# A change to a kernel

A Trainium2 kernel in raw Bass. Each change is traced through the code before it is run; then its result is given, and at the end why.

## The inputs

From the reference program:

~~~python
D_MODEL = 1024
BATCH = 1
SEQ = 256
DEPTH = 1
HEAD_DIM = 64
Q_BLOCK = 128
N_BRANCH = 4
BRANCH_WIDTH = 256
MOBA_HEADS = 4
MOBA_BLOCK = 256
MOBA_TOPK = 3
DIFF_HEADS = 4
DIFF_QK_DIM = 32
DIFF_V_DIM = 2 * DIFF_QK_DIM
SB_HEADS = 4
SWA_Q_HEADS = 4
SWA_KV_HEADS = 2
SWA_WINDOW = 128
REL_BUCKETS = 32
REL_MAX_DIST = 128
N_BIAS_HEADS = MOBA_HEADS + DIFF_HEADS + SWA_Q_HEADS
N_GROUPS = 4
EXPERTS_PER_GROUP = 8
N_EXPERTS = N_GROUPS * EXPERTS_PER_GROUP
EXPERT_TOPK = 2
D_EXPERT = 512
MOE_BLOCK = 128
NORM_EPS = 1e-6
MOBA_COLS = 3 * MOBA_HEADS * HEAD_DIM
DIFF_COLS = DIFF_HEADS * (4 * DIFF_QK_DIM + DIFF_V_DIM)
SB_COLS = 3 * SB_HEADS * HEAD_DIM
SWA_COLS = (SWA_Q_HEADS + 2 * SWA_KV_HEADS) * HEAD_DIM
IN_COLS = MOBA_COLS + DIFF_COLS + SB_COLS + SWA_COLS
kernel_name = "hybrid_gated_moba_diff_stickbreak_swa_hmoe"
_drawn_inputs = setup_inputs
def setup_inputs(seed: int = 0) -> dict:
    key = jax.random.key(seed)
    ks = jax.random.split(key, 24)
    def nrm(k, shape, scale):
        return jax.random.normal(k, shape, jnp.float32) * scale
    return {
        "x": nrm(ks[0], (BATCH, SEQ, D_MODEL), 1.0),
        "rel_bias": nrm(ks[1], (REL_BUCKETS, N_BIAS_HEADS), 0.5),
        "g_mix": 1.0 + nrm(ks[2], (DEPTH, D_MODEL), 0.02),
        "w_in": nrm(ks[3], (DEPTH, D_MODEL, IN_COLS), D_MODEL ** -0.5),
        "diff_lq1": nrm(ks[4], (DEPTH, DIFF_QK_DIM), 0.1),
        "diff_lk1": nrm(ks[5], (DEPTH, DIFF_QK_DIM), 0.1),
        "diff_lq2": nrm(ks[6], (DEPTH, DIFF_QK_DIM), 0.1),
        "diff_lk2": nrm(ks[7], (DEPTH, DIFF_QK_DIM), 0.1),
        "diff_subln": 1.0 + nrm(ks[8], (DEPTH, DIFF_V_DIM), 0.02),
        "swa_sinks": nrm(ks[9], (DEPTH, SWA_Q_HEADS), 1.0),
        "w_gate": nrm(ks[10], (DEPTH, N_BRANCH, D_MODEL, D_MODEL), D_MODEL ** -0.5),
        "w_br": nrm(ks[11], (DEPTH, N_BRANCH, BRANCH_WIDTH, D_MODEL), BRANCH_WIDTH ** -0.5),
        "w_o": nrm(ks[12], (DEPTH, D_MODEL, D_MODEL), D_MODEL ** -0.5),
        "g_ffn": 1.0 + nrm(ks[13], (DEPTH, D_MODEL), 0.02),
        "w_route_group": nrm(ks[14], (DEPTH, D_MODEL, N_GROUPS), D_MODEL ** -0.5),
        "b_route_group": nrm(ks[15], (DEPTH, N_GROUPS), 0.01),
        "w_route_expert": nrm(ks[16], (DEPTH, D_MODEL, N_EXPERTS), D_MODEL ** -0.5),
        "b_route_expert": nrm(ks[17], (DEPTH, N_EXPERTS), 0.01),
        "w1": nrm(ks[18], (DEPTH, N_EXPERTS, D_MODEL, D_EXPERT), D_MODEL ** -0.5),
        "w3": nrm(ks[19], (DEPTH, N_EXPERTS, D_MODEL, D_EXPERT), D_MODEL ** -0.5),
        "w2": nrm(ks[20], (DEPTH, N_EXPERTS, D_EXPERT, D_MODEL), D_EXPERT ** -0.5),
        "g_final": 1.0 + nrm(ks[21], (D_MODEL,), 0.02),
    }
def setup_inputs(seed=0):
    import zlib
    import numpy as np
    out = dict(_drawn_inputs(seed))
    spreads = {}
    factors = {'diff_subln': 9.782,
     'swa_sinks': 45.652,
     'b_route_group': 64.0,
     'b_route_expert': 4.767,
     'g_final': 7.523,
     'g_ffn': 3.242}
    for name, (base, spread) in spreads.items():
        noise = np.random.default_rng([zlib.crc32(name.encode()), seed]).standard_normal(out[name].shape)
        drawn = base * np.exp(spread * noise) if base else spread * noise
        out[name] = jnp.asarray(drawn.astype(out[name].dtype))
    for name, factor in factors.items():
        out[name] = (out[name] * factor).astype(out[name].dtype)
    return out
~~~

## The kernel

This version passes the check below. Parts that the changes do not touch are left out, as marked.

~~~python
from contextlib import ExitStack
# ... lines 2 to 7 stand in the diff
AX = mybir.AxisListType.X
P = 128
TOK = 256
NT = TOK // P
D = 1024
KD = D // P
HD = 64
EPS = 1e-6
BANK = 512
NEG = 1.0e30
C_ID, C_GE, C_LT, C_ONE, C_SLOT, C_IOTA, C_DIAG = 0, 128, 256, 384, 512, 576, 608
C_EPS, C_UNIT, C_W = 992, 993, 994
CAP = 64
NG, EPG = 4, 8
NE = NG * EPG
DE = 512
CE = DE // P
# ... lines 25 to 31 stand in the diff
LOOPS = 4
MAP = 3 * P
TILE_COLS = [(0, P), (P, MAP)]
A_, B_, C_BR, D_ = range(4)
QK = dict(Aq=0, Ak=2, Bq1=4, Bq2=5, Bk1=6, Bk2=7, Cq=8, Ck=10, Dq=12, Dk=14)
V_AT = [0, 256, 512, 768]
LAM_INIT = 0.2
def projection_blocks():
    s64, s32 = HD ** -0.5, 32 ** -0.5
    out = []
    out += [(0, 128 * i, "T", i, (-s64 if i < 2 else 1.0)) for i in range(4)]
    out += [(1, 0, "V", (A_, t), 1.0) for t in range(NT)]
    out += [(1, 256, "T", 4, -s32), (1, 384, "T", 5, -s32)]
    out += [(2, 0, "T", 6, 1.0), (2, 128, "T", 7, 1.0)]
    out += [(2, 256, "V", (B_, t), 1.0) for t in range(NT)]
# ... lines 47 to 53 stand in the diff
    ends = [max(i for i, b in enumerate(blocks) if b[0] == u) + 1 for u in range(6)]
    stream = [("in", u, 0) for u in range(6)] + [("gate", 0, 0), ("gate", 0, 1)]
    for b in range(1, 4):
# ... lines 57 to 65 stand in the diff
            size = 4
            for n in shape[1:]:
                size *= n
            if offset is None:
                offset = at[0]
                at[0] += (size + 31) // 32 * 32
            return nc.alloc_sbuf_tensor_at(name, list(shape), dt, offset=offset)
        sem = lambda name: ctx.enter_context(nc.semaphore(name))
        bank = [ctx.enter_context(nc.psum_tensor(f"bank{i}", [P, BANK], F32)) for i in range(8)]
# ... lines 75 to 81 stand in the diff
        gmix = place("gmix", [P, KD])
        gffn = place("gffn", [P, KD])
        sub = place("sub", [P, HD])
        sinks = place("sinks", [P, 4])
        nsink = place("nsink", [P, 4])
        lqk = place("lqk", [P, 2, 2, 32])
        lam = place("lam", [P, 8])
        ss = place("ss", [P, 2])
        rs = place("rs", [P, 2])
        nm = place("nm", [P, 2, 2, 2])
        lsum = place("lsum", [P, 2, 2, 2])
        esink = place("esink", [P, 2, 2])
# ... lines 94 to 105 stand in the diff
        bmask = place("bmask", [12, MAP], offset=shared + 7168 + 64 + 1536)
        dvec = place("dvec", [12, MAP], offset=shared + 7168 + 64 + 3072)
        at[0] = ring_at
        qk = place("qk", [P, 16, TOK])
        bias = place("bias", [P, 12, TOK])
        prob0 = place("prob0", [P, 2, MAP])
        prob = (prob0, prob1)
        assert at[0] <= ring_at + 8 * UNIT
        at[0] = shared
        xT = place("xT", [P, KD, P])
# ... lines 116 to 124 left out
        eg = place("eg", [P, NT, NG])
# ... lines 126 to 131 left out
        asg = place("asg", [P, NT, NE])
        gate = place("gate", [P, NT, NE])
# ... lines 134 to 138 left out
        assert at[0] <= ring_at
        dram_vec = nc.dram_tensor("dram_vec", (12, MAP), F32, kind="Internal").ap()
        ident = cst[:, C_ID:C_ID + P]
        at_or_after = cst[:, C_GE:C_GE + P]
        before = cst[:, C_LT:C_LT + P]
        ones = cst[:, C_ONE:C_ONE + P]
        slot_no = cst[:, C_SLOT:C_SLOT + CAP]
# ... lines 146 to 156 stand in the diff
        main, over = moe_sems("moe"), moe_sems("over")
        s_over_unit = [sem(f"s_over_unit{i}") for i in range(PAIR_UNITS)]
        s_over_slot = sem("s_over_slot")
        def arrived(eng, unit):
            eng.wait_ge(s_unit[unit % RING1], 16 * (unit // RING1 + 1))
        def slot_of(n):
            return (n + FIRST) % RING
        def unit_value(n, i=0):
            k = slot_of(n)
            first = (k - FIRST) % RING
            return i * (16 * PAIR_UNITS * STEP // RING) + 16 * (slot_uses[k] + (n - first) // RING + 1)
# ... lines 168 to 171 left out
        def expert_source(r, expert):
            w = (a["w1"], a["w3"], a["w2"])[r // 2]
            e = expert + r % 2
            rows = CE if r >= 4 else KD
# ... lines 176 to 180 left out
        def _(sp):
            for t in range(NT):
                sp.dma_start(x[:, t, :], a["x"][0, t * P:(t + 1) * P, :]).then_inc(s_x[t], 16)
            sp.dma_start(cst[:], a["constants"]).then_inc(s["cst"], 16)
            sp.dma_start(gmix[:], a["g_mix"][0].rearrange("(p k) -> p k", k=KD)).then_inc(s["small"], 16)
            sp.dma_start(relb[:], a["rel_bias"]).then_inc(s["small"], 16)
            sp.dma_start(onehot[:], a["bucket_onehot"]).then_inc(s["small"], 16)
            sp.dma_start(bmask[:], a["bias_mask"]).then_inc(s["small"], 16)
            for i, n in enumerate(("diff_lq1", "diff_lk1", "diff_lq2", "diff_lk2")):
                sp.dma_start(lqk[:, i // 2, i % 2, :], a[n][0].partition_broadcast(P)).then_inc(s["small"], 16)
            sp.dma_start(sub[:], a["diff_subln"][0].partition_broadcast(P)).then_inc(s["small"], 16)
            sp.dma_start(sinks[:], a["swa_sinks"][0].partition_broadcast(P)).then_inc(s["small"], 16)
            def released(u):
                kind, i, n = stream[u]
                if kind == "in":
                    sp.wait_ge(s["proj"], ends[i])
                elif kind == "gate":
                    sp.wait_ge(s["gate"], 4 * i + 2 * n + 2)
# ... lines 199 to 205 stand in the diff
                if u >= RING1:
                    released(u - RING1)
                dst = units[u % RING1]
# ... lines 209 to 215 stand in the diff
                elif kind == "br":
                    src = a["w_br"][0, i].rearrange("(c p) n -> p c n", p=P)
                    dst = dst[:, 0:2 * D].rearrange("p (c n) -> p c n", c=2)
                else:
                    src = w_o[:, :, BANK * i:BANK * (i + 1)]
                    dst = dst[:].rearrange("p (k n) -> p k n", k=KD)
                sp.dma_start(dst, src).then_inc(s_unit[u % RING1], 16)
            def load_expert_unit(n, i=0, loop=False):
                if n < RING and not loop:
# ... lines 225 to 230 stand in the diff
                    sp.wait_ge(*free_of(n - RING, i))
                p, r = divmod(n, PAIR_UNITS)
                sp.dma_start(unit_view(slot_of(n), r), expert_source(r, (i * STEP + p) * 2)).then_inc(s_unit[slot_of(n)], 16)
            head = 2 * PAIR_UNITS
            for n in range(head):
                load_expert_unit(n)
            span = STEP * PAIR_UNITS
            with sp.Fori(0, LOOPS) as i:
# ... lines 239 to 242 left out
            sp.wait_ge(s["flag"], 1)
            crowded = sp.value_load(flag[0:1, 0:1])
            with sp.If(crowded > CAP):
                sp.wait_ge(main["Y"], 2 * PAIRS)
                with sp.Fori(0, BLOCKS - 1) as b:
                    with sp.Fori(0, PAIRS) as p:
                        sp.wait_ge(over["comb"], b * PAIRS + p + 1)
                        for r in range(PAIR_UNITS):
                            sp.dma_start(unit_view(r, r), expert_source(r, p * 2)).then_inc(s_over_unit[r], 16)
                sp.wait_ge(over["comb"], (BLOCKS - 1) * PAIRS + 1)
            sp.wait_ge(main["comb"], PAIRS)
            for t in range(NT):
                sp.wait_ge(s["fx"], t + 1)
                sp.dma_start(out[0, t * P:(t + 1) * P, :], x[:, t, :]).then_inc(s["stored"], 16)
            sp.wait_ge(s["stored"], 16 * NT)
        @block.gpsimd
        def _(pool):
            pool.wait_ge(s["dvec"], 1)
# ... lines 261 to 266 stand in the diff
        def _(act):
            chain = [0]
            def link(ins):
                chain[0] += 1
                ins.then_inc(s["chain_a"], 1)
                act.wait_ge(s["chain_a"], chain[0])
            act.dma_start(gffn[:], a["g_ffn"][0].rearrange("(p k) -> p k", k=KD)).then_inc(s["wr"], 16)
            act.dma_start(wr[:, :, 0:NG], a["w_route_group"][0].rearrange("(p k) n -> p k n", k=KD)).then_inc(s["wr"], 16)
            act.dma_start(wr[:, :, NG:], a["w_route_expert"][0].rearrange("(p k) n -> p k n", k=KD)).then_inc(s["wr"], 16)
            act.dma_start(rbias[:, 0:NG], a["b_route_group"][0].partition_broadcast(P)).then_inc(s["wr"], 16)
            act.dma_start(rbias[:, NG:], a["b_route_expert"][0].partition_broadcast(P)).then_inc(s["wr"], 16)
            def root(n, src, scale, dst, done):
                act.wait_ge(s["sums"], n)
                nc.scalar.activation(dst, src, ACT.Sqrt, bias=eps, scale=scale).then_inc(done, 1)
# ... lines 281 to 288 stand in the diff
                if kind in "TK":
                    return qk[:, to, :], src, scale
# ... lines 291 to 300 stand in the diff
                pr = prob[par]
                if b == D_:
                    act.wait_ge(s["norm"], h + 1)
                    for t in range(NT):
                        nc.scalar.activation(esink[:, par, t:t + 1], sinks[:, h:h + 1], ACT.Exp,
# ... lines 306 to 308 left out
                if b == C_BR:
                    link(nc.scalar.activation(pr[:, 1, :], pr[:, 0, :], ACT.Abs))
                    link(nc.scalar.activation(pr[:, 1, :], pr[:, 1, :], ACT.Exp, scale=-1.0))
                    return
                for mp in range(2 if b == B_ else 1):
                    for t, (c0, c1) in enumerate(TILE_COLS):
                        last = nc.scalar.activation(pr[:, mp, c0:c1], pr[:, mp, c0:c1], ACT.Exp, scale=-1.0,
                                                    bias=nm[:, par, mp, t:t + 1], accum_out=lsum[:, par, mp, t:t + 1])
                last.then_inc(s["maps"] if b == B_ else s["probs"], 1)
            def keys_on_rows(st):
                if st >= 1:
                    act.wait_ge(s["pv"], st)
                if st // 4 == C_BR:
                    act.wait_ge(s["dd"], st % 4 + 1)
                    nc.scalar.activation(pT[:], prob[st % 2][:, 0, :], ACT.Exp).then_inc(s["pt"], 1)
                else:
                    act.wait_ge(s["ptps"], st + 1)
                    nc.scalar.activation(pT[:], bank[2][:, 0:MAP], ACT.Copy).then_inc(s["pt"], 1)
            exponentials(0)
            for st in range(16):
# ... lines 329 to 331 left out
                    keys_on_rows(st)
                if ahead:
                    exponentials(ahead)
                if b == C_BR:
                    keys_on_rows(st)
# ... lines 337 to 342 stand in the diff
                    act.wait_ge(s["mrg"], 4 * (b - 1) + h + 1)
                nc.scalar.activation(sig[:, t, n * BANK:(n + 1) * BANK], bank[4 + st % 2][:], ACT.Tanh,
                                     scale=0.5).then_inc(s["tanh"], 1)
                if st == 7:
# ... lines 347 to 356 stand in the diff
            nc.scalar.activation(eg[:], ge[:], ACT.Exp).then_inc(s["e2"], 1)
            act.wait_ge(s["eg"], 2)
            nc.scalar.activation(m[:, 6, :], m[:, 5, :], ACT.Exp).then_inc(s["e2"], 1)
            def experts(z, p, first=False):
# ... lines 361 to 367 left out
                nc.scalar.activation(hidT[:].rearrange("p c q -> p (c q)"), bank[4][:], ACT.Copy).then_inc(z["hT"], 1)
# ... lines 369 to 371 left out
                nc.scalar.activation(y[:, 0:BANK], bank[6][:], ACT.Copy).then_inc(z["y0"], 1)
# ... lines 373 to 391 left out
        def _(dve):
# ... lines 393 to 397 left out
            def squares(t, junk):
                nc.vector.tensor_tensor_reduce(out=junk, in0=x[:, t, :], in1=x[:, t, :], scale=1.0, scalar=0.0,
                                               op0=ALU.mult, op1=ALU.add, accum_out=ss[:, t:t + 1]).then_inc(s["sums"], 1)
            def normalise(t, n, done):
                dve.wait_ge(s["rms"], n)
                link(nc.vector.reciprocal(rs[:, t:t + 1], rs[:, t:t + 1]))
                nc.vector.tensor_scalar(hk[:, t, :, :], x[:, t, :].rearrange("p (q k) -> p k q", k=KD),
                                        rs[:, t:t + 1], None, ALU.mult).then_inc(done, 1)
            def scaled(dst, src, g, done):
                nc.vector.tensor_tensor(dst, src, g.unsqueeze(2).broadcast_to([P, 2, TOK]), ALU.mult).then_inc(done, 1)
            for t in range(NT):
                dve.wait_ge(s_x[t], 16)
                squares(t, hk[:, t].rearrange("p k q -> p (k q)"))
            for t in range(NT):
                normalise(t, t + 1, s["hk"])
            dve.wait_ge(s["small"], 16 * 10)
# ... lines 414 to 422 stand in the diff
            link(nc.vector.tensor_scalar(nsink[:], sinks[:], -1.0, None, ALU.mult))
            dve.wait_ge(s["lame"], 1)
            link(nc.vector.tensor_tensor(lam[:, 4:5], lam[:, 3:4], lam[:, 2:3], ALU.subtract))
            link(nc.vector.tensor_scalar(lam[:, 5:6], lam[:, 4:5], -LAM_INIT, None, ALU.add))
            neg_lam = lam[:, 5:6]
            def block_out(i):
                unit, col, kind, to, scale = blocks[i]
                src = bank[i % 8][:, 0:TOK]
                if kind in "TK":
                    return qk[:, to, :], src, scale
# ... lines 433 to 442 stand in the diff
                    keys = bias[:, table, 127::-1] if t == 0 else bias[:, table, 255::-1]
                    last = nc.vector.tensor_tensor_reduce(out=prob[par][:, mp, c0:c1], in0=src[:, c0:c1], in1=keys,
                                                          scale=1.0, scalar=4.0 * NEG, op0=ALU.add, op1=ALU.min,
                                                          accum_out=nm[:, par, mp, t:t + 1])
                return last
            def front(st):
# ... lines 449 to 451 left out
                if st >= 2:
                    dve.wait_ge(s["pt"], st - 1)
# ... lines 454 to 456 left out
                elif b == C_BR:
# ... lines 458 to 484 left out
            def log_weights(st):
                pr = prob[st % 2]
                dve.wait_ge(s["ptps"], st + 1)
                nc.vector.tensor_tensor(pr[:, 0, :], pr[:, 0, :], bank[2][:, 0:MAP], ALU.subtract).then_inc(s["dd"], 1)
            def head_output(st):
                b, h = divmod(st, 4)
                par = st % 2
                if b in (A_, D_):
# ... lines 493 to 496 left out
                    dve.wait_ge(s["pv"], st + 1)
# ... lines 498 to 500 left out
                else:
                    dve.wait_ge(s["pv"], st + 1)
                    last = nc.vector.tensor_copy(o[:, :, h * HD:(h + 1) * HD],
                                                 bank[3][:, 0:P].rearrange("p (t d) -> p t d", t=NT))
                last.then_inc(s["oev"], 1)
            def head_norms():
                heads = o[:].rearrange("p t (h d) -> p (t h) d", d=HD)
                dve.wait_ge(s["oev"], 8)
# ... lines 509 to 511 left out
                nc.vector.tensor_reduce(rms, sq, AX, ALU.add).then_inc(s["bsq"], 1)
                dve.wait_ge(s["brms"], 1)
                link(nc.vector.reciprocal(rms, rms))
                link(nc.vector.tensor_tensor(heads, heads, rms.unsqueeze(2).broadcast_to([P, 8, HD]), ALU.mult))
                nc.vector.tensor_tensor(heads, heads, sub[:].unsqueeze(1).broadcast_to([P, 8, HD]),
                                        ALU.mult).then_inc(s["ob"], 1)
            def turned(b):
                dve.wait_ge(s["oTps"], b + 1)
                if b >= 1:
                    dve.wait_ge(s["br"], 4 * b)
                nc.vector.tensor_copy(oT[:].rearrange("p c t -> p (c t)"), bank[7][:]).then_inc(s["oTs"], 1)
            def merge(b, j):
# ... lines 524 to 526 left out
                dve.wait_ge(s["br"], 4 * b + j + 1)
                dve.wait_ge(s["tanh"], 4 * b + j + 1)
                to = merged[:, t, cols] if b == 0 else chunk
                gated = nc.vector.scalar_tensor_tensor(out=to, in0=chunk, scalar=1.0, in1=bank[6 + j % 2][:],
                                                       op0=ALU.add, op1=ALU.mult)
                if b == 0:
                    gated.then_inc(s["mrg"], 1)
                else:
                    link(gated)
                    nc.vector.tensor_tensor(merged[:, t, cols], merged[:, t, cols], chunk, ALU.add).then_inc(s["mrg"], 1)
            front(0)
            for st in range(16):
# ... lines 539 to 549 left out
                    softplus(ahead)
                head_output(st)
                if b >= 1:
                    merge(b - 1, h)
                if ahead and ahead // 4 == C_BR and ahead != 8:
# ... lines 555 to 570 stand in the diff
            for t in range(NT):
                normalise(t, NT + t + 1, s["hk2"])
# ... lines 573 to 579 stand in the diff
            t32 = lambda ap: ap.unsqueeze(2).broadcast_to([P, NT, NE])
            iota = lambda n: cst[:, C_IOTA:C_IOTA + n].unsqueeze(1).broadcast_to([P, NT, n])
            dve.wait_ge(s["lg_ps"], 1)
            link(V.tensor_tensor(lg[:], bank[4][:, 0:NT * (NG + NE)].rearrange("p (t n) -> p t n", t=NT),
                                 rbias[:].unsqueeze(1).broadcast_to([P, NT, NG + NE]), ALU.add))
            link(V.tensor_reduce(m[:, 0, :], lg[:, :, 0:NG], AX, ALU.max))
            V.tensor_tensor(ge[:], lg[:, :, 0:NG], t4(m[:, 0, :]), ALU.subtract).then_inc(s["eg"], 1)
            dve.wait_ge(s["eg"], 1)
            link(V.tensor_scalar(cg[:], ge[:], 0.0, -float(NE), ALU.is_equal, ALU.mult))
# ... lines 589 to 591 left out
            dve.wait_ge(s["e2"], 1)
            link(V.tensor_reduce(m[:, 2, :], eg[:], AX, ALU.add))
            link(V.reciprocal(m[:, 2, :], m[:, 2, :]))
            link(V.tensor_scalar(ohg[:], ohg[:], -1.0, NEG, ALU.add, ALU.mult))
# ... lines 596 to 609 left out
            V.tensor_tensor(asg[:], oh1[:], oh2[:], ALU.add).then_inc(s["asg"], 1)
            V.tensor_tensor(m[:, 5, :], m[:, 4, :], m[:, 3, :], ALU.subtract).then_inc(s["eg"], 1)
            dve.wait_ge(s["e2"], 2)
# ... lines 613 to 633 left out
            def weighted(z, p, pair, first=False):
# ... lines 635 to 637 left out
                V.tensor_tensor(pickw[:].rearrange("p t (g s) -> p t g s", g=2),
                                pick[:].rearrange("p t (g s) -> p t g s", g=2),
                                gate[:, :, bass.ds(2 * pair, 2)].unsqueeze(3).broadcast_to([P, NT, 2, CAP]),
                                ALU.mult).then_inc(z["Pw"], 1)
            def gathered(z, p, first=False):
                for half in range(2):
                    dve.wait_ge(z["gat"], 2 * p + half + 1)
                    if not first:
                        dve.wait_ge(z["B"], p)
                    V.tensor_tensor(xT[:, 4 * half:4 * half + 4, :],
                                    bank[6 + half][:].rearrange("p (k q) -> p k q", k=4),
                                    gffn[:, 4 * half:4 * half + 4].unsqueeze(2).broadcast_to([P, 4, P]),
                                    ALU.mult).then_inc(z["xT"], 1)
            def hidden(z, p, first=False):
# ... lines 652 to 655 left out
                V.tensor_tensor(hid[:], sg[:].rearrange("p (q c) -> p c q", c=CE),
                                bank[5][:].rearrange("p (q c) -> p c q", c=CE), ALU.mult).then_inc(z["hid"], 1)
            def outputs(z, p, first=False):
# ... lines 659 to 661 left out
                V.tensor_copy(pickT[:].rearrange("p t q -> p (t q)"), bank[5][:, 0:TOK]).then_inc(z["ST"], 1)
                dve.wait_ge(z["Y"], 2 * p + 2)
                V.tensor_copy(y[:, BANK:], bank[7][:]).then_inc(z["y1"], 1)
# ... lines 665 to 704 left out
            for t in range(NT):
                dve.wait_ge(s["rms"], 2 * NT + t + 1)
                link(V.reciprocal(rs[:, t:t + 1], rs[:, t:t + 1]))
                V.scalar_tensor_tensor(out=x[:, t, :], in0=x[:, t, :], scalar=rs[:, t:t + 1], in1=gfin[:],
                                       op0=ALU.mult, op1=ALU.mult).then_inc(s["fx"], 1)
        @block.tensor
        def _(pe):
            mm = nc.tensor.matmul
            def transpose_rows(src, done):
                for j in range(4):
                    for kk in range(2):
                        for t in range(NT):
                            c = kk * TOK + t * P
                            last = nc.tensor.transpose(bank[j][:, c:c + P], src(t, 2 * j + kk), ident)
                    last.then_inc(done, 1)
            pe.wait_ge(s["small"], 16 * 10)
            mm(bank[7][0:12, 0:MAP], relb[:], onehot[:], start=True, stop=True).then_inc(s["tr1"], 1)
# ... lines 722 to 750 stand in the diff
            pe.wait_ge(s["projD"], nb // 2)
            def qk_rows(b, h):
                half = slice((h % 2) * HD, (h % 2) * HD + HD)
                if b == A_:
                    return [(QK["Aq"] + h // 2, QK["Ak"] + h // 2, half)]
                if b == B_:
                    rows = slice(32 * h, 32 * h + 32)
                    return [(QK["Bq1"], QK["Bk1"], rows), (QK["Bq2"], QK["Bk2"], rows)]
                if b == C_BR:
                    return [(QK["Cq"] + h // 2, QK["Ck"] + h // 2, half)]
                return [(QK["Dq"] + h // 2, QK["Dk"] + h // 2, half)]
            def scores(st):
# ... lines 763 to 766 left out
                for i, (qb, kb, r) in enumerate(maps):
                    dst = bank[i if b == B_ else st % 2]
                    if b == C_BR:
                        mm(dst[:, 0:TOK], qk[r, kb, 0:P], qk[r, qb, :], start=True, stop=True)
                        last = mm(dst[:, TOK:MAP], qk[r, kb, P:TOK], qk[r, qb, P:TOK], start=True, stop=True)
                    else:
                        mm(dst[:, 0:P], qk[r, qb, 0:P], qk[r, kb, 0:P], start=True, stop=True)
                        last = mm(dst[:, P:MAP], qk[r, qb, P:TOK], qk[r, kb, :], start=True, stop=True)
                last.then_inc(s["scores"], 1)
# ... lines 776 to 790 stand in the diff
                pe.wait_ge(s["probs"], st + 1)
                if st >= 1:
                    pe.wait_ge(s["pt"], st)
                if st // 4 == C_BR:
                    mm(bank[2][:, 0:MAP], at_or_after, prob[st % 2][:, 1, :], start=True, stop=False, skip_group_check=True)
                    last = mm(bank[2][:, P:TOK], ones, prob[st % 2][:, 1, TOK:MAP], start=False, stop=True,
# ... lines 797 to 801 left out
                last.then_inc(s["ptps"], 1)
            def values(st):
                b, h = divmod(st, 4)
                pe.wait_ge(s["pt"], st + 1)
                if st >= 1:
                    pe.wait_ge(s["oev"], st)
# ... lines 808 to 810 left out
                mm(bank[3][:, HD:2 * HD], pT[:, TOK:MAP], vv[:, 1, c:c + HD], start=False, stop=True).then_inc(s["pv"], 1)
            def turn(b):
                if b == B_:
                    pe.wait_ge(s["ob"], 1)
                pe.wait_ge(s["oev"], 4 * b + 4)
                if b >= 1:
                    pe.wait_ge(s["mrg"], 4 * b)
# ... lines 818 to 821 left out
                last.then_inc(s["oTps"], 1)
            def branch(b, j):
                n, t = divmod(j, 2)
                unit = where[("br", b, 0)]
                w = units[unit % RING1][:, 0:2 * D].rearrange("p (c n) -> p c n", c=2)
                arrived(pe, unit)
                pe.wait_ge(s["oTs"], b + 1)
                if 4 * b + j >= 2:
                    pe.wait_ge(s["mrg"], 4 * b + j - 1)
# ... lines 831 to 833 left out
                last.then_inc(s["br"], 1)
# ... lines 835 to 844 left out
                values(st)
                if b >= 1:
                    branch(b - 1, h)
            turn(3)
            for j in range(4):
# ... lines 850 to 866 stand in the diff
            pe.wait_ge(s["h2T"], 4)
            pe.wait_ge(s["wr"], 16 * 5)
# ... lines 869 to 875 stand in the diff
            mm(bank[5][:, 0:NE], before, asg[:, 0, :], start=True, stop=True)
            mm(bank[5][:, NE:2 * NE], ones, asg[:, 0, :], start=True, stop=False)
            mm(bank[5][:, NE:2 * NE], before, asg[:, 1, :], start=False, stop=True)
            mm(bank[5][:, 2 * NE:3 * NE], ones, asg[:, 0, :], start=True, stop=False)
            mm(bank[5][:, 2 * NE:3 * NE], ones, asg[:, 1, :], start=False, stop=True).then_inc(s["pos"], 1)
            pe.wait_ge(s["flag"], 1)
            def gather(z, p, first=False):
# ... lines 883 to 886 left out
                for half in range(2):
                    for k in range(4 * half, 4 * half + 4):
                        c = (k % 4) * P
                        for t in range(NT):
                            last = mm(bank[6 + half][:, c:c + P], hk[:, t, k, :], pick[:, t, :],
                                      start=(t == 0), stop=(t == NT - 1))
                    last.then_inc(z["gat"], 1)
            def up(z, p, slots, here, first=False):
                pe.wait_ge(z["xT"], 2 * p + 2)
                for w in range(2):
                    if not first:
                        pe.wait_ge((z["hT"], z["ST"])[w], p)
# ... lines 899 to 915 left out
            def down(z, p, slots, here):
                pe.wait_ge(z["hT"], p + 1)
# ... lines 918 to 1014 left out
~~~

## The check

Each version is built for the chip and then run in the instruction-level simulator with its race detector on. The run must end, and the outputs must be finite and agree with the reference within bounds. A version can fail by a data race, a semaphore race, a deadlock, NaN or inf, wrong values, a read of memory that it has not written, or a refusal by the build. The simulator fills memory that was never written with NaN and refuses most reads of bytes that still belong to an earlier tile.

## Change 1, to the kernel above

~~~diff
--- before.py
+++ after.py
@@ -2,6 +2,7 @@
 import concourse.bass as bass
 from concourse import mybir
 F32 = mybir.dt.float32
+F32R = mybir.dt.float32r
 I32 = mybir.dt.int32
 ALU = mybir.AluOpType
 ACT = mybir.ActivationFunctionType
@@ -25,7 +26,8 @@
 PAIRS = NE // 2
 BLOCKS = TOK // CAP
 UNIT = 4096
-RING, RING1 = 9, 7
+RING, RING1 = 9, 5
+FIRST = 7
 PAIR_UNITS = 6
 PEEL = 2
 STEP = 3
@@ -47,7 +49,7 @@
     out += [(3, 128 * i, "T", 8 + i, (s64 if i < 2 else 1.0)) for i in range(4)]
     out += [(4, 0, "V", (C_BR, t), 1.0) for t in range(NT)]
     out += [(4, 256, "T", 12, -s64), (4, 384, "T", 13, -s64)]
-    out += [(5, 0, "K", 14, 1.0), (5, 64, "K", 15, 1.0), (5, 128, "W", None, 1.0)]
+    out += [(5, 0, "T", 14, 1.0), (5, 128, "T", 15, 1.0), (5, 384, "W", None, 1.0)]
     return out
 def hybrid_decoder_layer(nc, a, out):
     blocks = projection_blocks()
@@ -57,9 +59,9 @@
         stream += [("gate", b, 0), ("br", b - 1, 0), ("gate", b, 1)]
     stream += [("br", 3, 0), ("wo", 0, 0), ("wo", 1, 0)]
     slot_uses = [sum(u % RING1 == s for u in range(len(stream))) for s in range(RING)]
-    slot_uses[7] = slot_uses[8] = 0
+    slot_uses = [n if k < RING1 else 0 for k, n in enumerate(slot_uses)]
     where = {x: u for u, x in enumerate(stream)}
-    FIRST = len(stream) % RING1
+    split = [x for x in stream if x[0] != "br"]
     with ExitStack() as ctx:
         at = [16512]
         def place(name, shape, dt=F32, offset=None):
@@ -75,7 +77,9 @@
         cst = place("cst", [P, C_W])
         x = place("x", [P, NT, D])
         hk = place("hk", [P, NT, KD, P])
-        hT = place("hT", [P, KD, TOK])
+        hT_at = at[0]
+        hT_hi = place("hT_hi", [P, KD, TOK], F32R)
+        h2T = place("h2T", [P, KD, TOK], offset=hT_at)
         merged = hk[:].rearrange("p t k q -> p t (k q)")
         wr = place("wr", [P, KD, NG + NE])
         rbias = place("rbias", [P, NG + NE])
@@ -94,12 +98,15 @@
         shared = at[0]
         ring_at = 229344 - RING * UNIT * 4
         units = [place(f"unit{s}", [P, UNIT], offset=ring_at + 4 * UNIT * ((s + 2) % RING)) for s in range(RING)]
+        low = [place(f"low{s}", [P, KD, BANK], F32R, offset=ring_at + 4 * UNIT * ((s + 2) % RING)) for s in range(RING1)]
+        high = [place(f"high{i}", [P, KD, BANK], F32R, offset=ring_at + 4 * UNIT * (RING1 + i + 2)) for i in range(2)]
         vv = place("vv", [P, NT, 896])
         sig = place("sig", [P, NT, D])
         o = place("o", [P, NT, 256])
         oT = place("oT", [P, 2, TOK])
         pT = place("pT", [P, MAP])
         prob1 = place("prob1", [P, 2, MAP])
+        hT_lo = place("hT_lo", [P, KD, TOK], F32R)
         assert at[0] <= ring_at, (at[0], ring_at)
         relb = place("relb", [32, 12], offset=shared + 7168)
         onehot = place("onehot", [32, MAP], offset=shared + 7168 + 64)
@@ -146,11 +153,42 @@
         eps = cst[:, C_EPS:C_EPS + 1]
         unit1 = cst[:, C_UNIT:C_UNIT + 1]
         names = """cst small wr late scratch biasT hk tr1 dvec lamx lame proj projA projD scores sread norm probs maps logs
-            ptps dd pt gate tanh pv oev bsq brms ob oTps oTs br mrg mTps mTA mTD wo h2ps h2T lg_ps eg sums e2 asg
+            ptps dd pt gate tanh pv oev bsq brms ob oTps oTs br mrg mTps mTh mTl hTh hTl high low wo h2ps h2T lg_ps eg sums e2 asg
             pos flag fx stored chain_a chain_d rms hk2"""
         s = {n: sem("s_" + n) for n in names.split()}
         s_x = [sem(f"s_rows{t}") for t in range(NT)]
         s_unit = [sem(f"s_unit{i}") for i in range(RING)]
+        def parts(xi, half):
+            u = where[split[xi]]
+            ks = slice(4 * half, 4 * half + 4)
+            w = units[u % RING1][:].rearrange("p (k n) -> p k n", k=KD)[:, ks, :]
+            hi, lo = high[xi % 2][:, ks, :], low[u % RING1][:, ks, :]
+            if split[xi] != ("in", 5, 0):
+                return [(w, hi, lo)]
+            out = []
+            for kv in range(2):
+                twice = lambda ap: ap[:, :, kv * P:(kv + 1) * P].rearrange("p k (g d) -> p k g d", g=2)
+                src = w[:, :, TOK + kv * HD:TOK + (kv + 1) * HD].unsqueeze(2).broadcast_to([P, 4, 2, HD])
+                out.append((src, twice(hi), twice(lo)))
+            return out + [(w[:, :, 384:], hi[:, :, 384:], lo[:, :, 384:])]
+        def part_free(eng, xi):
+            if xi >= 2:
+                kind, i, n = split[xi - 2]
+                if kind == "in":
+                    eng.wait_ge(s["proj"], ends[i])
+                else:
+                    eng.wait_ge(s["gate"], 4 * i + 2 * n + 2)
+        def high_part(act, xi, half):
+            arrived(act, where[split[xi]])
+            part_free(act, xi)
+            for w, hi, lo in parts(xi, half):
+                last = nc.scalar.activation(hi, w, ACT.Copy)
+            last.then_inc(s["high"], 1)
+        def low_part(eng, ops, xi, half):
+            eng.wait_ge(s["high"], 2 * xi + half + 1)
+            for w, hi, lo in parts(xi, half):
+                last = ops.tensor_tensor(lo, w, hi.bitcast(F32), ALU.subtract)
+            last.then_inc(s["low"], 1)
         def moe_sems(tag):
             ns = "P Pw gat xT A B sg hid hTp STp hT ST Y y0 y1 comb".split()
             return {n: sem(f"s_{tag}_{n}") for n in ns}
@@ -199,7 +237,7 @@
                 elif kind == "br":
                     sp.wait_ge(s["br"], 4 * i + 4)
                 else:
-                    sp.wait_ge(s["wo"], 3 + i)
+                    sp.wait_ge(s["wo"], 4)
             w_in = a["w_in"][0].rearrange("(p k) n -> p k n", k=KD)
             w_o = a["w_o"][0].rearrange("(p k) n -> p k n", k=KD)
             for u, (kind, i, n) in enumerate(stream):
@@ -209,7 +247,7 @@
                 if kind == "in":
                     wide = min(BANK, 2816 - BANK * i)
                     src = w_in[:, :, BANK * i:BANK * i + wide]
-                    dst = dst[:].rearrange("p (k n) -> p k n", k=KD)[:, :, 0:wide]
+                    dst = dst[:].rearrange("p (k n) -> p k n", k=KD)[:, :, BANK - wide:]
                 elif kind == "gate":
                     src = a["w_gate"][0, i].rearrange("(p k) n -> p k n", k=KD)[:, :, BANK * n:BANK * (n + 1)]
                     dst = dst[:].rearrange("p (k n) -> p k n", k=KD)
@@ -225,6 +263,8 @@
                     k = slot_of(n)
                     if k < RING1:
                         released(max(u for u in range(len(stream)) if u % RING1 == k))
+                    elif k < FIRST:
+                        sp.wait_ge(s["wo"], 4)
                     else:
                         sp.wait_ge(s["pv"], 16)
                 else:
@@ -261,6 +301,9 @@
             pool.dma_start(dram_vec, dvec[:]).then_inc(s["scratch"], 16)
             pool.wait_ge(s["scratch"], 16)
             pool.dma_start(bias[:], bass.AP(dram_vec.tensor, 0, [[1, P], [MAP, 12], [1, TOK]])).then_inc(s["biasT"], 16)
+            for xi in (14, 15):
+                for half in range(2):
+                    low_part(pool, nc.gpsimd, xi, half)
             pool.wait_ge(s["hk2"], NT)
             pool.dma_start(gfin[:], a["g_final"].partition_broadcast(P)).then_inc(s["late"], 16)
         @block.scalar
@@ -281,8 +324,6 @@
             act.wait_ge(s["cst"], 16)
             for t in range(NT):
                 root(t + 1, ss[:, t:t + 1], 1.0 / D, rs[:, t:t + 1], s["rms"])
-            act.wait_ge(s["lamx"], 1)
-            nc.scalar.activation(lam[:, 2:4], lam[:, 0:2], ACT.Exp).then_inc(s["lame"], 1)
             def block_out(i):
                 unit, col, kind, to, scale = blocks[i]
                 src = bank[i % 8][:, 0:TOK]
@@ -291,10 +332,25 @@
                 if kind == "V":
                     return vv[:, to[1], V_AT[to[0]]:V_AT[to[0]] + 256], src, scale
                 return vv[:, :, V_AT[3]:V_AT[3] + P], src.rearrange("p (t n) -> p t n", t=NT), scale
-            for i in range(0, len(blocks), 2):
-                act.wait_ge(s["proj"], i + 1)
-                dst, src, scale = block_out(i)
-                nc.scalar.activation(dst, src, ACT.Copy, scale=scale).then_inc(s["projA"], 1)
+            for j in range(4):
+                act.wait_ge(s["tr1"], j + 2)
+                for k in (2 * j, 2 * j + 1):
+                    last = nc.scalar.activation(hT_hi[:, k, :], bank[j][:, (k % 2) * TOK:(k % 2 + 1) * TOK], ACT.Copy,
+                                                scale=gmix[:, k:k + 1])
+                last.then_inc(s["hTh"], 1)
+            for xi in range(2):
+                for half in range(2):
+                    high_part(act, xi, half)
+            act.wait_ge(s["lamx"], 1)
+            nc.scalar.activation(lam[:, 2:4], lam[:, 0:2], ACT.Exp).then_inc(s["lame"], 1)
+            for u in range(6):
+                for i in range(ends[u - 1] if u else 0, ends[u]):
+                    if i % 2 == 0:
+                        act.wait_ge(s["proj"], i + 1)
+                        dst, src, scale = block_out(i)
+                        nc.scalar.activation(dst, src, ACT.Copy, scale=scale).then_inc(s["projA"], 1)
+                for half in range(2):
+                    high_part(act, u + 2, half)
             def exponentials(st):
                 b, h = divmod(st, 4)
                 par = st % 2
@@ -337,6 +393,8 @@
                 if ahead and ahead // 4 == C_BR:
                     l = prob[ahead % 2][:, 1, :]
                     nc.scalar.activation(l, l, ACT.Ln, bias=unit1).then_inc(s["logs"], 1)
+                if st >= 2:
+                    high_part(act, 8 + (st - 2) // 2, st % 2)
                 n, t = divmod(h, 2)
                 act.wait_ge(s["gate"], st + 1)
                 if b >= 1:
@@ -347,10 +405,12 @@
                     act.wait_ge(s["bsq"], 1)
                     nc.scalar.activation(lsum[:].rearrange("p a b t -> p (a b t)"), lsum[:].rearrange("p a b t -> p (a b t)"),
                                          ACT.Sqrt, bias=eps, scale=1.0 / HD).then_inc(s["brms"], 1)
-            for j in range(0, 4, 2):
+            for half in range(2):
+                high_part(act, 15, half)
+            for j in range(4):
                 act.wait_ge(s["mTps"], j + 1)
-                nc.scalar.activation(hT[:, 2 * j:2 * j + 2, :].rearrange("p k t -> p (k t)"), bank[j][:],
-                                     ACT.Copy, scale=0.5).then_inc(s["mTA"], 1)
+                nc.scalar.activation(hT_hi[:, 2 * j:2 * j + 2, :].rearrange("p k t -> p (k t)"), bank[j][:],
+                                     ACT.Copy, scale=0.5).then_inc(s["mTh"], 1)
             for t in range(NT):
                 root(NT + t + 1, ss[:, t:t + 1], 1.0 / D, rs[:, t:t + 1], s["rms"])
             act.wait_ge(s["eg"], 1)
@@ -414,9 +474,15 @@
             dve.wait_ge(s["tr1"], 1)
             nc.vector.tensor_tensor(dvec[:], bank[7][0:12, 0:MAP], bmask[:], ALU.add).then_inc(s["dvec"], 1)
             for j in range(4):
-                dve.wait_ge(s["tr1"], j + 2)
-                scaled(hT[:, 2 * j:2 * j + 2, :], bank[j][:].rearrange("p (k t) -> p k t", k=2),
-                       gmix[:, 2 * j:2 * j + 2], s["hk"])
+                dve.wait_ge(s["hTh"], j + 1)
+                for k in (2 * j, 2 * j + 1):
+                    last = nc.vector.scalar_tensor_tensor(out=hT_lo[:, k, :], in0=bank[j][:, (k % 2) * TOK:(k % 2 + 1) * TOK],
+                                                          scalar=gmix[:, k:k + 1], in1=hT_hi[:, k, :].bitcast(F32),
+                                                          op0=ALU.mult, op1=ALU.subtract)
+                last.then_inc(s["hTl"], 1)
+            for xi in range(2):
+                for half in range(2):
+                    low_part(dve, nc.vector, xi, half)
             link(nc.vector.tensor_tensor(lqk[:, :, 0, :], lqk[:, :, 0, :], lqk[:, :, 1, :], ALU.mult))
             nc.vector.tensor_reduce(lam[:, 0:2], lqk[:, :, 0, :], AX, ALU.add).then_inc(s["lamx"], 1)
             link(nc.vector.tensor_scalar(sub[:], sub[:], 1.0 - LAM_INIT, None, ALU.mult))
@@ -433,10 +499,14 @@
                 if kind == "V":
                     return vv[:, to[1], V_AT[to[0]]:V_AT[to[0]] + 256], src, scale
                 return vv[:, :, V_AT[3]:V_AT[3] + P], src.rearrange("p (t n) -> p t n", t=NT), scale
-            for i in range(1, len(blocks), 2):
-                dve.wait_ge(s["proj"], i + 1)
-                dst, src, scale = block_out(i)
-                nc.vector.tensor_scalar(dst, src, scale, None, ALU.mult).then_inc(s["projD"], 1)
+            for u in range(6):
+                for i in range(ends[u - 1] if u else 0, ends[u]):
+                    if i % 2:
+                        dve.wait_ge(s["proj"], i + 1)
+                        dst, src, scale = block_out(i)
+                        nc.vector.tensor_scalar(dst, src, scale, None, ALU.mult).then_inc(s["projD"], 1)
+                for half in range(2):
+                    low_part(dve, nc.vector, u + 2, half)
             dve.wait_ge(s["biasT"], 16)
             def biased(par, mp, src, table):
                 for t, (c0, c1) in enumerate(TILE_COLS):
@@ -555,16 +625,20 @@
                     softplus(ahead)
                 if st == 7:
                     head_norms()
+                if 2 <= st < 14:
+                    low_part(dve, nc.vector, 8 + (st - 2) // 2, st % 2)
             turned(3)
             for j in range(4):
                 merge(3, j)
-            for j in range(1, 4, 2):
-                dve.wait_ge(s["mTps"], j + 1)
-                nc.vector.tensor_scalar(hT[:, 2 * j:2 * j + 2, :].rearrange("p k t -> p (k t)"), bank[j][:], 0.5, None,
-                                        ALU.mult).then_inc(s["mTD"], 1)
+            for j in range(4):
+                dve.wait_ge(s["mTh"], j + 1)
+                pair = slice(2 * j, 2 * j + 2)
+                nc.vector.scalar_tensor_tensor(out=hT_lo[:, pair, :].rearrange("p k t -> p (k t)"), in0=bank[j][:],
+                                               scalar=0.5, in1=hT_hi[:, pair, :].bitcast(F32).rearrange("p k t -> p (k t)"),
+                                               op0=ALU.mult, op1=ALU.subtract).then_inc(s["mTl"], 1)
             for t in range(NT):
                 for n in range(2):
-                    dve.wait_ge(s["wo"], 2 * t + n + 1)
+                    dve.wait_ge(s["wo"], 2 * n + t + 1)
                     cols = slice(n * BANK, (n + 1) * BANK)
                     link(nc.vector.tensor_tensor(x[:, t, cols], x[:, t, cols], bank[4 + 2 * t + n][:], ALU.add))
                 squares(t, hk[:, t].rearrange("p k q -> p (k q)"))
@@ -573,7 +647,7 @@
             dve.wait_ge(s["wr"], 16 * 5)
             for j in range(4):
                 dve.wait_ge(s["h2ps"], j + 1)
-                scaled(hT[:, 2 * j:2 * j + 2, :], bank[j][:].rearrange("p (k t) -> p k t", k=2),
+                scaled(h2T[:, 2 * j:2 * j + 2, :], bank[j][:].rearrange("p (k t) -> p k t", k=2),
                        gffn[:, 2 * j:2 * j + 2], s["h2T"])
             V = nc.vector
             t4 = lambda ap: ap.unsqueeze(2).broadcast_to([P, NT, NG])
@@ -722,29 +796,32 @@
             pe.wait_ge(s["cst"], 16)
             pe.wait_ge(s["hk"], NT)
             transpose_rows(lambda t, k: hk[:, t, k, :], s["tr1"])
-            pe.wait_ge(s["hk"], NT + 4)
+            def three(dst, a_hi, a_lo, b_hi, b_lo, first, last):
+                mm(dst, a_hi, b_hi, start=first, stop=False)
+                mm(dst, a_hi, b_lo, start=False, stop=False)
+                return mm(dst, a_lo, b_hi, start=False, stop=last)
+            pe.wait_ge(s["hTl"], 4)
             pe.wait_ge(s["dvec"], 1)
             for i, (u, col, kind, to, scale) in enumerate(blocks):
-                arrived(pe, u)
-                w = units[u][:].rearrange("p (k n) -> p k n", k=KD)
+                hi, lo = high[u % 2], low[u % RING1]
                 if i >= 8:
                     pe.wait_ge((s["projA"], s["projD"])[i % 2], (i - 8) // 2 + 1)
                 dst = bank[i % 8]
-                for k in range(KD):
-                    go = dict(start=(k == 0), stop=(k == KD - 1))
-                    if kind == "T":
-                        last = mm(dst[:, 0:TOK], w[:, k, col:col + P], hT[:, k, :], **go)
-                    elif kind == "K":
-                        for g in range(2):
-                            last = mm(dst[g * HD:(g + 1) * HD, 0:TOK], w[:, k, col:col + HD], hT[:, k, :], **go)
-                    elif kind == "V":
-                        t = to[1]
-                        last = mm(dst[:, 0:TOK], hT[:, k, t * P:(t + 1) * P], w[:, k, col:col + TOK], **go)
-                if kind == "W":
-                    for t in range(NT):
-                        for k in range(KD):
-                            last = mm(dst[:, t * P:(t + 1) * P], hT[:, k, t * P:(t + 1) * P], w[:, k, col:col + P],
-                                      start=(k == 0), stop=(k == KD - 1))
+                tiles = range(NT) if kind == "W" else [to[1] if kind == "V" else None]
+                for t in tiles:
+                    for k in range(KD):
+                        pe.wait_ge(s["low"], 2 * u + k // 4 + 1)
+                        go = (k == 0, k == KD - 1)
+                        if kind == "T":
+                            c = slice(col, col + P)
+                            last = three(dst[:, 0:TOK], hi[:, k, c], lo[:, k, c], hT_hi[:, k, :], hT_lo[:, k, :], *go)
+                        else:
+                            rows = slice(t * P, (t + 1) * P)
+                            wide = P if kind == "W" else TOK
+                            to_cols = slice(t * P, (t + 1) * P) if kind == "W" else slice(0, TOK)
+                            c = slice(col, col + wide)
+                            last = three(dst[:, to_cols], hT_hi[:, k, rows], hT_lo[:, k, rows], hi[:, k, c], lo[:, k, c],
+                                         *go)
                 last.then_inc(s["proj"], 1)
             nb = len(blocks)
             pe.wait_ge(s["projA"], (nb + 1) // 2)
@@ -776,15 +853,15 @@
             def gate_half(st, half):
                 b, h = divmod(st, 4)
                 n, t = divmod(h, 2)
-                unit = where[("gate", b, n)]
-                w = units[unit % RING1][:].rearrange("p (k n) -> p k n", k=KD)
-                if half == 0:
-                    arrived(pe, unit)
-                    if st >= 2:
-                        pe.wait_ge(s["tanh"], st - 1)
+                xi = split.index(("gate", b, n))
+                hi, lo = high[xi % 2], low[where[split[xi]] % RING1]
+                pe.wait_ge(s["low"], 2 * xi + half + 1)
+                if half == 0 and st >= 2:
+                    pe.wait_ge(s["tanh"], st - 1)
+                rows = slice(t * P, (t + 1) * P)
                 for k in range(4 * half, 4 * half + 4):
-                    last = mm(bank[4 + st % 2][:], hT[:, k, t * P:(t + 1) * P], w[:, k, :],
-                              start=(k == 0), stop=(k == KD - 1))
+                    last = three(bank[4 + st % 2][:], hT_hi[:, k, rows], hT_lo[:, k, rows], hi[:, k, :], lo[:, k, :],
+                                 k == 0, k == KD - 1)
                 if half:
                     last.then_inc(s["gate"], 1)
             def middle(st):
@@ -850,17 +927,17 @@
                 branch(3, j)
             pe.wait_ge(s["mrg"], 16)
             transpose_rows(lambda t, k: merged[:, t, :].rearrange("p (q k) -> p k q", k=KD)[:, k, :], s["mTps"])
-            pe.wait_ge(s["mTA"], 2)
-            pe.wait_ge(s["mTD"], 2)
             pe.wait_ge(s["tanh"], 16)
-            for t in range(NT):
-                for n in range(2):
-                    unit = where[("wo", n, 0)]
-                    w = units[unit % RING1][:].rearrange("p (k n) -> p k n", k=KD)
-                    arrived(pe, unit)
+            for n in range(2):
+                xi = split.index(("wo", n, 0))
+                hi, lo = high[xi % 2], low[where[split[xi]] % RING1]
+                for t in range(NT):
+                    rows = slice(t * P, (t + 1) * P)
                     for k in range(KD):
-                        last = mm(bank[4 + 2 * t + n][:], hT[:, k, t * P:(t + 1) * P], w[:, k, :],
-                                  start=(k == 0), stop=(k == KD - 1))
+                        pe.wait_ge(s["mTl"], k // 2 + 1)
+                        pe.wait_ge(s["low"], 2 * xi + k // 4 + 1)
+                        last = three(bank[4 + 2 * t + n][:], hT_hi[:, k, rows], hT_lo[:, k, rows], hi[:, k, :], lo[:, k, :],
+                                     k == 0, k == KD - 1)
                     last.then_inc(s["wo"], 1)
             pe.wait_ge(s["hk2"], NT)
             transpose_rows(lambda t, k: hk[:, t, k, :], s["h2ps"])
@@ -869,7 +946,7 @@
             R = NG + NE
             for t in range(NT):
                 for k in range(KD):
-                    last = mm(bank[4][:, t * R:(t + 1) * R], hT[:, k, t * P:(t + 1) * P], wr[:, k, :],
+                    last = mm(bank[4][:, t * R:(t + 1) * R], h2T[:, k, t * P:(t + 1) * P], wr[:, k, :],
                               start=(k == 0), stop=(k == KD - 1))
             last.then_inc(s["lg_ps"], 1)
             pe.wait_ge(s["asg"], 1)
~~~

### Trace

1. The hunks, in order.
- F32R is added. RING1 goes 7→5, and FIRST is fixed at 7.
- Unit 5 blocks become T,T,W at columns 0, 128 and 384.
- slot_uses is rebuilt, and `split` lists the stream without "br".
- hT is replaced by hT_hi, with h2T on the same bytes. low[0..4], high[0..1] and hT_lo are new.
- Semaphores mTh, mTl, hTh, hTl, high and low are added; mTA and mTD go. Helpers parts, part_free, high_part and low_part are new.
- SP: "wo" release waits for 4, unit 5 lands at columns 256.., and slots 5 and 6 wait for wo.
- Pool: low parts of xi 14 and 15.
- ACT: hT_hi, high parts and a moved lam Exp.
- DVE: hT_lo, low parts and a new wo count.
- PE: three-term products, and n outside t for wo.

2. Space, in bytes. 16512 + cst 4000 + x, hk, hT_hi 24576 + wr 1152 + rbias 160 + gmix, gffn 64 + sub 256 + sinks, nsink 64 + lqk 512 + lam, ss, rs, nm, lsum, esink 192 gives shared = 47488. Then vv 7168, sig 8192, o 2048, oT 2048, pT 1536, prob1 3072 and hT_lo 8192 give 79744. ring_at = 229344 − 147456 = 81888. The assertion holds with 2144 spare.

3. Overlays. Slot s sits at ring position (s+2)%9, so units 0..4 take 2..6, and low covers the same. high[i] uses `RING1 + i + 2`, positions 7 and 8, the old units 5 and 6. qk fills position 0 (16384), and bias + prob0 take 15360 in position 1. qk, bias, prob0, low and high do not overlap one another. relb to dvec end at shared+11840, below hT_lo at shared+24064.

4. Unit 5. wide = 2816−2560 = 256, and the DMA fills columns 256..511. The k heads come from 256+64kv and are doubled into 128kv..128kv+127; v is 384..511 in place. Does the low part overwrite a source still needed? The first two outputs end at column 255 and their sources begin at 256, so no. PE reads columns 0..255 and 384..511, all written. The doubled heads are what the old "K" loop put in both partition halves.

5. Operand legality. All three products in `three` pair F32R with F32R, and every F32R tile is written by a compute engine under that type; subtractions read hi through bitcast(F32). The doubling patterns are [P,4,2,64]. GpSimd's `low_part(pool, nc.gpsimd, ...)` touches SBUF only. The Trainium skill does not say what float32r matmul demands beyond dtype, so some risk of refusal remains. Start flags: start only on the first product, stop on the last. In "W" the second group's start clears the bank's bits after the first group has ended, so no sum is lost.

6. hT_hi. ACT reads gmix without waiting on small; is that ordered? It waits `s["tr1"]` at j+2, and PE raised tr1 only after `pe.wait_ge(s["small"], 16 * 10)`, which covers all ten small DMAs. DVE reads bank j after hTh j+1, so the two engines never share a bank at once. PE reuses banks 0..7 after hTl 4 and dvec.

7. Projection trips; ends = 4, 8, 12, 16, 20, 23. ACT does high 0 and 1, then waits lamx; DVE does low 0 and 1 first, then raises lamx, and waits lame later. No cycle. At u=0 ACT evacuates i=0,2 and then splits xi 2, needing proj 4. PE's unit 1 needs low 3 and 4, already made. At i=8 PE waits projA 1. At u=5, xi 7 waits for unit 7 (slot 2, loaded after proj 12) and proj 23. The final waits are projA 12 and projD 11 for 23 blocks, which match.

8. Stream reloads with five slots: u11 waits gate 2, u12 gate 4, u13 gate 6, u14 br 4, u15 gate 8, u16 gate 10, u17 br 8, u18 gate 12, u19 gate 14. ACT iteration st splits xi = 8+(st−2)//2. st=2: xi 8 is u8, after proj 16, with buffer free at gate 2. st=10: xi 12 is u14, which needs br 4, issued by PE in iterations 4..7. st=14: xi 14 is u18, behind u17's br 8, issued in 8..11, and buffer free at gate 14. Each is behind work already issued.

9. Could PE iteration st wait on a low part that waits on PE? gate_half(st) uses xi = 6+st//2. For st=4 that is xi 8, low 17 and 18, made by DVE in iterations 2 and 3. DVE iteration 3 needs pv 4, which PE issues in its iteration 3. PE's later `s["tanh"] >= st-1` wants ACT iteration st−2. No cycle in the printed waits; lines 539-549 and 835-844 are not shown.

10. `low` is incremented by two engines. DVE makes 28 (xi 0..13); Pool makes 29..32. Can Pool's first increment precede DVE's 28th? Pool waits high 29. ACT raises it in iteration 14, waiting gate 14, and that gate alone needs only low 26, so it does not close the question. But before it ACT runs exponentials(15), which has `act.wait_ge(s["norm"], h + 1)` with h=3. The norm comes from DVE's front of stage 15, and DVE is strict FIFO. If front(15) is issued in iteration 14 (an unshown line; `ahead` suggests it), it follows the low part at the end of iteration 13. The order then holds, and PE's waits at 27 and 28 cannot be met by Pool.

11. Buffer reuse. high[xi%2] is rewritten after the projections or gates of xi−2; those waited low, so DVE's or Pool's reads of hi are over as well. A slot is reloaded after the same matmuls. The in-place low write follows ACT's read through `high`.

12. Output projection. hT_hi is rewritten after mTps, which PE raises after every gate matmul. DVE forms hT_lo after mTh, and PE waits mTl k//2+1. PE counts wo in order (n,t); DVE waits 2n+t+1: 1, 3, 2, 4, and reads bank 4+2t+n, correct in each case. xi 15 needs gate 16 and u19, both available before mTps is consumed. h2T overwrites hT_hi after h2ps, which follows hk2 and all four wo. Its readers take h2T, and `scaled` fills it.

13. Expert ring. slot_of(0)=7 and slot_of(1)=8 wait pv 16; n=2..6 use slots 0..4, released by br 12, gate 16, br 16, wo 4, wo 4. n=7 and 8 use slots 5 and 6 after wo 4, when high is dead. slot_uses are 4 for slots 0..4 and 0 elsewhere: n=2 expects 16·5 and n=7 expects 16, matching increments. The MoE tiles over vv, sig, o, oT, pT and prob1 (lines 116-138 partly unseen) have visible writers, such as gfin after hk2, that follow wo.

14. Weighing. No printed line gives a fault. Three products restore nearly fp32 accuracy, dropping only low×low, so values should stay within bounds. The riskiest new access is Pool's in-place low part with its shared semaphore, closed by the norm wait in exponentials(15) ahead of high 29. What remains is a float32r rule of the builder, or the unshown placement of front. The forecast is a pass.

Verdict before the run: it passes the check (chance of passing: 84 in 100).

### Result

The version passed the check.

## Why change 1 passed

A near version deadlocked:

~~~text
DeadlockException: Deadlock detected!
simulate(): machine quiescent with 33 timeline(s) still parked — deadlock:
  core 0 I-144: parked on SemWait { wait: SyncWait { sync_type: semaphore, id: 111, ant_name: Some("s_proj"), wait_mode: sem_ge_imm, wait_value: Some(4), wait_reg: None }, receive_overhead_ns: 0 }
  core 0 I-1695: parked on SemWait { wait: SyncWait { sync_type: semaphore, id: 138, ant_name: Some("s_hTl"), wait_mode: sem_ge_imm, wait_value: Some(4), wait_reg: None }, receive_overhead_ns: 12 }
[cut]
~~~

From that version to this one:

~~~diff
--- before.py
+++ after.py
@@ -325,6 +325,4 @@
             for t in range(NT):
                 root(t + 1, ss[:, t:t + 1], 1.0 / D, rs[:, t:t + 1], s["rms"])
-            act.wait_ge(s["lamx"], 1)
-            nc.scalar.activation(lam[:, 2:4], lam[:, 0:2], ACT.Exp).then_inc(s["lame"], 1)
             def block_out(i):
                 unit, col, kind, to, scale = blocks[i]
@@ -344,4 +342,6 @@
                 for half in range(2):
                     high_part(act, xi, half)
+            act.wait_ge(s["lamx"], 1)
+            nc.scalar.activation(lam[:, 2:4], lam[:, 0:2], ACT.Exp).then_inc(s["lame"], 1)
             for u in range(6):
                 for i in range(ends[u - 1] if u else 0, ends[u]):
~~~

The easiest break is the start-up handshake between the scalar and vector queues. On the vector queue, `dve.wait_ge(s["hTh"], j + 1)` and the low parts of xi 0 and 1 stand before the reduce that increments `lamx`. The scalar queue feeds them with its `hTh` increments and four `high_part` calls. In this version `act.wait_ge(s["lamx"], 1)` comes after both, so each wait is met by work already ahead of it.

In the near version that wait stood before the `hTh` loop. The scalar queue waited for `lamx`, and the vector queue waited for `hTh` 1 before it could reach `lamx`: a cycle of two in-order streams. The message prints `s_hTl` with value 4, the tensor queue's `pe.wait_ge(s["hTl"], 4)`, which follows from it. `s_proj` at 4 is likely SP's release of unit 0 before loading unit 5. The cut lines hide the pair itself, but the differing lines move only this wait and its `Exp`.

The rule comes from the code: a wait must not precede, on its own queue, the increments that its producer needs first. A chip running the near order would likely hang too (not run).

The trace in hindsight. The forecast was right. Step 7 decided it: the vector queue "does low 0 and 1 first, then raises lamx", after the scalar queue's high parts; step 6 had the `hTh` order. 

Step 14 ranked the Pool and vector increments of `low` as riskiest, while the near version failed at step 7's handshake. Steps 9 and 10 lean on left-out lines (the placement of `front` and the `norm` increment), and step 13 on the unprinted place of `gfin`. The pass settles step 5's doubt that the build might refuse float32r, and the simulated race over `low`; it settles nothing about the chip.

To carry over. When a change makes one engine's later work depend on a second engine's new output, list every wait that the second engine meets before producing it, and check that none needs something the first engine issues only after its new wait.
